# A change to a kernel

A Trainium2 kernel in Tile. Each change is traced through the code before it is run; then its result is given, and at the end why.

## The inputs

From the reference program:

~~~python
D_MODEL = 2048
BATCH = 1
SEQ = 256
DEPTH = 1
GDN_HEADS = 8
GDN_DK = D_MODEL // 16
GDN_DV = D_MODEL // GDN_HEADS
GDN_QK = GDN_HEADS * GDN_DK
GDN_V = GDN_HEADS * GDN_DV
CONV_WIDTH = 4
RET_HEADS = 8
RET_DK = D_MODEL // 16
RET_DV = D_MODEL // RET_HEADS
RET_QK = RET_HEADS * RET_DK
RET_V = RET_HEADS * RET_DV
ROPE_BASE = 10000.0
CHUNK = 64
D_FF = ((8 * D_MODEL // 3 + 255) // 256) * 256
EPS = 1e-6
IN_SPLITS = (2 * GDN_QK + GDN_V, GDN_V, GDN_HEADS, GDN_HEADS,
             RET_QK, RET_QK, RET_V, RET_V, D_MODEL, D_MODEL)
N_IN = sum(IN_SPLITS)
kernel_name = "hybrid_gdn_retention_gated_merge"
_drawn_inputs = setup_inputs
def setup_inputs(seed: int = 0) -> dict:
    key = jax.random.key(seed)
    ks = jax.random.split(key, 16)
    f32 = jnp.float32
    x = jax.random.normal(ks[0], (BATCH, SEQ, D_MODEL), f32)
    norm1_w = 1.0 + 0.02 * jax.random.normal(ks[1], (DEPTH, D_MODEL), f32)
    w_in = jax.random.normal(ks[2], (DEPTH, D_MODEL, N_IN), f32) * D_MODEL ** -0.5
    conv_w = jax.random.normal(ks[3], (DEPTH, CONV_WIDTH, 2 * GDN_QK + GDN_V), f32) * CONV_WIDTH ** -0.5
    a_log = jnp.log(jax.random.uniform(ks[4], (DEPTH, GDN_HEADS), f32, 1.0, 16.0))
    dt = jnp.exp(jax.random.uniform(ks[5], (DEPTH, GDN_HEADS), f32, float(np.log(1e-3)), float(np.log(1e-1))))
    dt_bias = dt + jnp.log(-jnp.expm1(-dt))
    gdn_norm_w = 1.0 + 0.02 * jax.random.normal(ks[6], (DEPTH, GDN_DV), f32)
    ret_norm_w = 1.0 + 0.02 * jax.random.normal(ks[7], (DEPTH, RET_V), f32)
    w_out = jax.random.normal(ks[8], (DEPTH, D_MODEL, D_MODEL), f32) * D_MODEL ** -0.5
    norm2_w = 1.0 + 0.02 * jax.random.normal(ks[9], (DEPTH, D_MODEL), f32)
    w_gate = jax.random.normal(ks[10], (DEPTH, D_MODEL, D_FF), f32) * D_MODEL ** -0.5
    w_up = jax.random.normal(ks[11], (DEPTH, D_MODEL, D_FF), f32) * D_MODEL ** -0.5
    w_down = jax.random.normal(ks[12], (DEPTH, D_FF, D_MODEL), f32) * D_FF ** -0.5
    norm_f_w = 1.0 + 0.02 * jax.random.normal(ks[13], (D_MODEL,), f32)
    return {"x": x, "norm1_w": norm1_w, "w_in": w_in, "conv_w": conv_w, "a_log": a_log,
            "dt_bias": dt_bias, "gdn_norm_w": gdn_norm_w, "ret_norm_w": ret_norm_w,
            "w_out": w_out, "norm2_w": norm2_w, "w_gate": w_gate, "w_up": w_up,
            "w_down": w_down, "norm_f_w": norm_f_w}
def setup_inputs(seed=0):
    import zlib
    import numpy as np
    out = dict(_drawn_inputs(seed))
    spreads = {}
    factors = {'norm1_w': 3.097,
     'gdn_norm_w': 26.863,
     'ret_norm_w': 26.787,
     'norm2_w': 12.971,
     'norm_f_w': 7.703}
    for name, (base, spread) in spreads.items():
        noise = np.random.default_rng([zlib.crc32(name.encode()), seed]).standard_normal(out[name].shape)
        drawn = base * np.exp(spread * noise) if base else spread * noise
        out[name] = __import__('jax').numpy.asarray(drawn.astype(out[name].dtype))
    for name, factor in factors.items():
        out[name] = (out[name] * factor).astype(out[name].dtype)
    return out
~~~

## The kernel

This version passes the check below. Parts that the changes do not touch are left out, as marked.

~~~python
from contextlib import ExitStack
import concourse.bass as bass
import concourse.tile as tile
from concourse import mybir
from concourse._compat import with_exitstack
F32 = mybir.dt.float32
F32R = mybir.dt.float32r
AF = mybir.ActivationFunctionType
ALU = mybir.AluOpType
P = 128
D = 2048
KT = D // P
S = 256
NC = S // P
EPS = 1e-6
FF = 5632
FT = FF // P
DK = 128
NBLK = 4
NWARM = 10
HOLD = 2
RAWB, HIB, LOB, T1B, T2B, AHEAD = 3, 3, 3, 7, 3, 1
PARTS = [(0, 15), (15, 30), (30, 44)]
C_ID, C_U, C_L = 0, 128, 256
C_IC = 384
C_MK = C_IC + 32
C_COS = C_MK + 5 * 32
C_SIN = C_COS + S
C_END = C_SIN + S
@with_exitstack
def kernel_body(
    ctx: ExitStack, tc: tile.TileContext,
    xT, wab, wqk, wtm, wout, wgate, wup, wdown,
    w1, w2, wf, convw, alog, dtb, gnw, rnw, cst, dmat, out,
):
    nc = tc.nc
    V, A_, PE, G = nc.vector, nc.scalar, nc.tensor, nc.gpsimd
    PSUM = bass.MemoryType.PSUM
    con = ctx.enter_context(tc.tile_pool(name="con", bufs=1))
    wts = ctx.enter_context(tc.tile_pool(name="wts", bufs=2))
    act = ctx.enter_context(tc.tile_pool(name="act", bufs=1))
    pp = ctx.enter_context(tc.tile_pool(name="pp", bufs=4, space=PSUM))
    mx = ctx.enter_context(tc.tile_pool(name="mx", bufs=4, space=PSUM))
    def ps_mix(name):
        return mx.tile([P, 512], F32, tag="mx", name=name)
    units = []
    loaded = []
    events = {}
    done = [0]
    def load_next(pieces=1, before=lambda q: None):
        if len(loaded) >= len(units):
            return
        src, n, name, _ = units[len(loaded)]
        raw = wts.tile([P, 2048], F32, tag="raw", name=f"raw_{name}", bufs=RAWB)
        hi = wts.tile([P, 2048], F32R, tag="hi", name=f"hi_{name}", bufs=HIB)
        lo = wts.tile([P, 2048], F32R, tag="lo", name=f"lo_{name}", bufs=LOB)
        for q in range(pieces):
            r = slice(q * n // pieces, (q + 1) * n // pieces)
            before(q)
            nc.sync.dma_start(raw[:, r], src[:, r])
            A_.activation(hi[:, r], raw[:, r], AF.Copy)
            V.tensor_tensor(out=lo[:, r], in0=raw[:, r], in1=hi[:, r].bitcast(F32), op=ALU.subtract)
        loaded.append((hi, lo))
    def after(n, fn):
        events.setdefault(done[0] + n, []).append(fn)
    def chain(gen):
        def step():
            try:
                next(gen)
            except StopIteration:
                return
            after(1, step)
        step()
    def run_units(ahead=AHEAD):
        while done[0] < len(units):
            i = done[0]
            while len(loaded) < min(len(units), i + 1 + ahead):
                load_next()
            hi, lo = loaded[i]
            loaded[i] = None
            done[0] += 1
            units[i][3](hi, lo)
            for fn in events.pop(done[0], []):
                fn()
    def flush():
        while events:
            done[0] += 1
            for fn in events.pop(done[0], []):
                fn()
    def feature_major(src, nk, ah, al, name, evac):
        def compute(hi, lo):
            ps = pp.tile([P, 512], F32, tag="pp", name=f"ps_{name}")
            o = ps[:, :S]
            g = nk if name != units[0][2] or ah is not uh else 4
            for k0 in range(0, nk, g):
                for k in range(k0, k0 + g):
                    PE.matmul(o, hi[:, k * P:(k + 1) * P], ah[:, k, :], start=(k == 0), stop=False)
                    PE.matmul(o, hi[:, k * P:(k + 1) * P], al[:, k, :], start=False, stop=False)
                for k in range(k0, k0 + g):
                    PE.matmul(o, lo[:, k * P:(k + 1) * P], ah[:, k, :], start=False, stop=(k == nk - 1))
            evac(o)
        units.append((src, nk * P, name, compute))
    def token_major(blk, uh, ul, name, evac):
        pst = []
        def part(kg):
            def compute(hi, lo):
                if kg == 0:
                    pst.extend(pp.tile([P, 512], F32, tag="pp", name=f"ps_{name}_{c}") for c in range(NC))
                for c in range(NC):
                    for j in range(4):
                        k = kg * 4 + j
                        w = hi[:, j * 512:(j + 1) * 512]
                        PE.matmul(pst[c], uh[:, k, c * P:(c + 1) * P], w, start=(k == 0), stop=False)
                        PE.matmul(pst[c], ul[:, k, c * P:(c + 1) * P], w, start=False, stop=False)
                for c in range(NC):
                    for j in range(4):
                        k = kg * 4 + j
                        PE.matmul(pst[c], uh[:, k, c * P:(c + 1) * P], lo[:, j * 512:(j + 1) * 512],
                                  start=False, stop=(k == KT - 1))
                if kg == 3:
                    evac(pst)
            return compute
        for kg in range(4):
            units.append((wtm[blk, kg], 2048, f"{name}_{kg}", part(kg)))
    w1s = con.tile([P, KT], F32, name="w1s")
    cs = con.tile([P, C_END], F32, name="cs")
    ident = cs[:, C_ID:C_ID + P]
    uincl = cs[:, C_U:C_U + P]
    lstr = cs[:, C_L:C_L + P]
    ones = con.tile([P, P], F32, name="ones")
    V.memset(ones, 1.0)
    wz = wts.tile([P, 2048], F32R, tag="lo", name="wz", bufs=LOB)
    V.memset(wz[:, 0:512].bitcast(F32), 0.0)
    A_.activation(wz[:, 512:1024], wz[:, 0:512].bitcast(F32), AF.Copy)
    pz = mx.tile([P, 512], F32, tag="mx", name="pz")
    for i in range(NWARM):
        PE.matmul(pz, wz[:, 512:640], wz[:, 512:1024], start=True, stop=True)
    mhalf = con.tile([P, 16], F32, name="mhalf")
    V.memset(mhalf, -0.5)
    rstd_t = con.tile([P, NC], F32, name="rstd_t")
    rstd_b = con.tile([P, S], F32, name="rstd_b")
    cosr = cs[:, C_COS:C_COS + S]
    sinr = cs[:, C_SIN:C_SIN + S]
    Ei = con.tile([P, NBLK, 4, P], F32, name="Ei")
    beta = con.tile([P, NC, 8], F32, name="beta")
    eg = con.tile([P, NC, 8], F32, name="eg")
    neg = con.tile([P, NC, 8], F32, name="neg")
    el = con.tile([P, NC, 8], F32, name="el")
    def rms_scale(ss, r, name):
        t = con.tile([P, NC], F32, tag="rms_t", name=f"rms_{name}")
        V.tensor_scalar(out=t, in0=ss, scalar1=1.0 / D, scalar2=EPS, op0=ALU.mult, op1=ALU.add)
        G.tensor_tensor(out=r, in0=t, in1=mhalf[:, :NC], op=ALU.pow)
        pb = ps_mix(f"rb_{name}")
        dg = con.tile([P, NC, P], F32, tag="rms_d", name=f"dg_{name}")
        for c in range(NC):
            V.tensor_scalar(out=dg[:, c], in0=ident, scalar1=r[:, c:c + 1], scalar2=None, op0=ALU.mult)
            PE.matmul(pb[:, c * P:(c + 1) * P], ones, dg[:, c], start=True, stop=True)
        return pb
    uh = act.tile([P, KT, S], F32R, tag="a0", name="uh")
    ul = act.tile([P, KT, S], F32R, tag="a1", name="ul")
    xs = act.tile([P, KT, S], F32, tag="a2", name="xs")
    xq = act.tile([P, KT, S], F32, tag="a3", name="xq")
    mm = []
    mix = tc.tile_pool(name="mix", bufs=1)
    mixp = mix.__enter__()
    def t1(name, n=S):
        return mixp.tile([P, 260], F32, tag="t1", name=name, bufs=T1B)[:, :n]
    def t2(name):
        return mixp.tile([P, 512], F32, tag="t2", name=name, bufs=T2B)
    def mt(shape, tag, name, dt=F32):
        return mixp.tile(shape, dt, tag=tag, name=name)
    cvw = mixp.tile([P, 32, 4], F32, name="cvw")
    gws = mixp.tile([P, S], F32, name="gws")
    def flat(t):
        return t.rearrange("p a b -> p (a b)")
    def v4(ps, n=P):
        return ps[:, :4 * n].rearrange("p (a b) -> p a b", a=4)
    def cb4(off, n):
        return cs[:, off:off + n].unsqueeze(1).to_broadcast([P, 4, n])
    def conv_unit(b, i, name, dst, then):
        def evac(o):
            if done[0] <= HOLD + 1:
                after(HOLD + 1 - done[0], lambda: finish(o))
            else:
                finish(o)
        def finish(o):
            cb = t1(f"cb_{name}", S + 3)
            G.memset(cb[:, 0:3], 0.0)
            V.tensor_tensor(out=cb[:, 3:], in0=o, in1=rstd_b, op=ALU.mult)
            cv = t1(f"cv_{name}")
            w = cvw[:, b * 8 + i]
            A_.activation(cv, cb[:, 0:S], AF.Copy, scale=w[:, 0:1])
            for j in range(1, 4):
                V.scalar_tensor_tensor(out=cv, in0=cb[:, j:j + S], scalar=w[:, j:j + 1], in1=cv,
                                       op0=ALU.mult, op1=ALU.add)
            sg = t1(f"sg_{name}")
            A_.activation(sg, cv, AF.Sigmoid)
            d = dst()
            V.tensor_tensor(out=d, in0=cv, in1=sg, op=ALU.mult)
            then(d)
        feature_major(wqk[b * 12 + i], KT, uh, ul, name, evac)
    def block(b):
        hs = slice(2 * b, 2 * b + 2)
        T = {}
        def norms(kind, src):
            ps = ps_mix(f"pss_{kind}{b}")
            for p in range(4):
                c, h = p // 2, p % 2
                PE.transpose(out=ps[:, p * P:(p + 1) * P], in_=src[:, h, c * P:(c + 1) * P], identity=ident)
            s0 = mt([P, NC, 2], f"s0{kind}", f"s0_{kind}{b}")
            for p in range(4):
                A_.activation(t1(f"jn_{kind}{b}{p}", P), ps[:, p * P:(p + 1) * P], AF.Square,
                              accum_out=s0[:, p // 2, p % 2:p % 2 + 1])
            ss = mt([P, NC, 2], f"ss{kind}", f"sse_{kind}{b}")
            V.tensor_scalar(out=ss, in0=s0, scalar1=EPS, scalar2=None, op0=ALU.add)
            r = mt([P, NC, 2], f"r{kind}", f"r_{kind}{b}")
            G.tensor_tensor(out=r, in0=ss, in1=mhalf[:, 0:4].rearrange("p (c h) -> p c h", c=NC), op=ALU.pow)
            return ss, r, ps
        def prefetch():
            T["sc"] = mt([P, 2, 3 * P], "sc", f"sc_{b}")
            nc.scalar.dma_start(T["sc"], dmat[b])
            T["rws"] = mt([P, 512], "rws", f"rws_{b}")
            nc.scalar.dma_start(T["rws"], rnw[:, b * 512:(b + 1) * 512])
        def head_dst(kind, h):
            def dst():
                if h == 0:
                    T[kind] = mt([P, 2, S], kind + "T", f"{kind}T_{b}")
                return T[kind][:, h]
            return dst
        def head_then(nxt=None, wait=1):
            def then(d):
                if nxt:
                    after(wait, nxt)
            return then
        def triangle():
# ... lines 236 to 281 left out
            MT = T["MT"] = mt([P, 4, P], "MT", f"MT_{b}")
# ... lines 283 to 285 left out
            Q = mt([P, 4, 32], "Pc", f"Q_{b}")
# ... lines 287 to 298 left out
            R = mt([P, 4, 32], "R", f"R_{b}")
            RT = mt([P, 4, 32], "RT", f"RT_{b}")
# ... lines 301 to 324 left out
            oa = T["oa"] = mt([P, NC, 512], "oa", f"oa_{b}")
            def two(name, lhs, rhs):
                ps = ps_mix(f"{name}_{b}")
                for h in range(2):
                    PE.matmul(ps[:, h * S:(h + 1) * S], lhs(h), rhs(h), start=True, stop=True)
                return ps
# ... lines 331 to 389 left out
        def v_then(h, d):
            def then(vt):
                T[f"vt{h}{d}"] = vt
                if d == 1:
                    after(2 if b == 0 and h == 0 else 1, lambda: v_tokens(h))
            return then
        def v_tokens(h):
            if h == 0:
                T["vs"] = mt([P, 2, NC, S], "vs", f"vs_{b}")
            pv = ps_mix(f"pv_{b}_{h}")
            for d in range(2):
                for c in range(NC):
                    PE.transpose(out=pv[:, c * S + d * P:c * S + (d + 1) * P], in_=T[f"vt{h}{d}"][:, c * P:(c + 1) * P],
                                 identity=ident)
            for c in range(NC):
                A_.activation(T["vs"][:, h, c], pv[:, c * S:(c + 1) * S], AF.Copy, scale=T["nk"][:, c, h:h + 1])
            T[f"v{h}"] = True
        def rot_evac(i):
            def evac(o):
                if i == 0:
                    T["rot"] = mt([P, 4, S], "rv", f"rot_{b}")
                ra = t1(f"ra_{b}_{i}")
                rb_ = t1(f"rb_{b}_{i}")
                V.tensor_tensor(out=ra, in0=o, in1=cosr, op=ALU.mult)
                V.tensor_tensor(out=rb_[0:64], in0=o[64:128], in1=sinr[64:128], op=ALU.mult)
                V.tensor_tensor(out=rb_[64:128], in0=o[0:64], in1=sinr[0:64], op=ALU.mult)
                V.tensor_tensor(out=T["rot"][:, i], in0=ra, in1=rb_, op=ALU.add)
                if i == 3:
                    after(1, scores)
            return evac
        def scores():
            rot = T["rot"]
            sc = T["sc"]
            for h in range(2):
                ps = ps_mix(f"psc_{b}_{h}")
                PE.matmul(ps[:, 0:S], rot[:, h, 0:P], rot[:, 2 + h], start=True, stop=True)
                PE.matmul(ps[:, S:S + P], rot[:, h, P:S], rot[:, 2 + h, P:S], start=True, stop=True)
                V.tensor_tensor(out=sc[:, h], in0=ps[:, 0:3 * P], in1=sc[:, h], op=ALU.mult)
        def rv_evac(pst):
            vr = T["vr"] = mt([P, NC, 512], "rv", f"vr_{b}")
            for c in range(NC):
                A_.activation(vr[:, c], pst[c], AF.Copy, scale=rstd_t[:, c:c + 1])
            after(1, retention)
        def retention():
# ... lines 434 to 455 left out
            for c in range(NC):
# ... lines 457 to 460 left out
                V.tensor_tensor(out=ob[:, c], in0=ob[:, c], in1=T["rws"], op=ALU.mult)
        def gate_evac(i, which, silu):
            def evac(pst):
                o = T[which]
                for c in range(NC):
                    sg = t2(f"gs_{b}_{i}_{c}")
                    A_.activation(sg, pst[c], AF.Sigmoid, scale=rstd_t[:, c:c + 1])
                    if silu:
                        V.scalar_tensor_tensor(out=sg, in0=pst[c], scalar=rstd_t[:, c:c + 1], in1=sg,
                                               op0=ALU.mult, op1=ALU.mult)
                    V.tensor_tensor(out=o[:, c], in0=o[:, c], in1=sg, op=ALU.mult)
                    if i == 3:
                        V.tensor_tensor(out=o[:, c], in0=o[:, c], in1=T["ob"][:, c], op=ALU.add)
                if i == 3:
                    if b == NBLK - 1:
                        merge(0)
                        merge(1)
                    else:
                        after(1, lambda: merge(0))
                        after(1, lambda: merge(1))
            return evac
        def merge(j):
            oa = T["oa"]
            if not mm:
                mm.append(act.tile([P, KT, S], F32R, tag="a2", name="mh"))
                mm.append(act.tile([P, KT, S], F32R, tag="a3", name="ml"))
# ... lines 487 to 509 left out
        for i, (which, silu) in enumerate((("ob", True), ("ob", False), ("oa", True), ("oa", False))):
# ... lines 511 to 514 left out
    def x_part(q):
        r = slice(4 * q, 4 * q + 4)
        nc.sync.dma_start(xs[:, r], xT[:, r])
        for k in range(4 * q, 4 * q + 4):
            A_.activation(uh[:, k], xs[:, k], AF.Copy, scale=w1s[:, k:k + 1])
            V.scalar_tensor_tensor(out=ul[:, k], in0=xs[:, k], scalar=w1s[:, k:k + 1],
                                   in1=uh[:, k].bitcast(F32), op0=ALU.mult, op1=ALU.subtract)
# ... lines 522 to 539 left out
        V.tensor_reduce(out=sx, in_=xq.rearrange("p k t -> p t k"), axis=mybir.AxisListType.X, op=ALU.add)
# ... lines 541 to 545 left out
        V.tensor_tensor(out=cosr, in0=cosr, in1=rstd_b, op=ALU.mult)
        V.tensor_tensor(out=sinr, in0=sinr, in1=rstd_b, op=ALU.mult)
    def decay():
# ... lines 549 to 551 left out
        V.tensor_tensor(out=wl, in0=wabs, in1=wh.bitcast(F32), op=ALU.subtract)
# ... lines 553 to 564 left out
        for c in range(NC):
            V.tensor_scalar(out=ab[:, c], in0=pab[:, c * 16:(c + 1) * 16], scalar1=rstd_t[:, c:c + 1],
                            scalar2=None, op0=ALU.mult)
        av = mt([P, NC, 8], "av", "av")
        V.tensor_tensor(out=av, in0=ab[:, :, 8:16], in1=dt8.unsqueeze(1).to_broadcast([P, NC, 8]), op=ALU.add)
        A_.activation(beta, ab[:, :, 0:8], AF.Sigmoid)
        ea = mt([P, 8], "ea", "ea")
        A_.activation(ea, al8, AF.Exp)
        tabs = mt([P, NC, 8], "tabs", "tabs")
        A_.activation(tabs, av, AF.Abs)
        tex = mt([P, NC, 8], "tex", "tex")
        A_.activation(tex, tabs, AF.Exp, scale=-1.0)
        tln = mt([P, NC, 8], "tln", "tln")
        A_.activation(tln, tex, AF.Ln, bias=1.0)
        sp = mt([P, NC, 8], "sp", "sp")
        V.scalar_tensor_tensor(out=sp, in0=av, scalar=0.0, in1=tln, op0=ALU.max, op1=ALU.add)
        gt = mt([P, NC, 8], "gt", "gt")
        V.scalar_tensor_tensor(out=gt, in0=sp, scalar=-1.0, in1=ea.unsqueeze(1).to_broadcast([P, NC, 8]),
                               op0=ALU.mult, op1=ALU.mult)
        gflat = gt.rearrange("p c h -> p (c h)")
        yield
        pe_ = ps_mix("pe")
        PE.matmul(pe_[:, 0:16], uincl, gflat, start=True, stop=True)
        PE.matmul(pe_[:, 16:32], lstr, gflat, start=True, stop=True)
        A_.activation(eg.rearrange("p c h -> p (c h)"), pe_[:, 0:16], AF.Exp)
        A_.activation(el.rearrange("p c h -> p (c h)"), pe_[:, 16:32], AF.Exp)
        V.tensor_scalar(out=neg, in0=eg, scalar1=-1.0, scalar2=None, op0=ALU.mult)
        for b in range(NBLK):
            pd = ps_mix(f"pd_{b}")
            lg = v4(t2(f"lg_{b}"))
            for p in range(4):
                c, h = p // 2, 2 * b + p % 2
                V.tensor_scalar(out=lg[:, p], in0=lstr, scalar1=gt[:, c, h:h + 1], scalar2=None, op0=ALU.mult)
                PE.matmul(pd[:, p * P:(p + 1) * P], lg[:, p], uincl, start=True, stop=True)
            A_.activation(Ei[:, b].rearrange("p a b -> p (a b)"), pd, AF.Exp)
            V.tensor_tensor(out=Ei[:, b], in0=Ei[:, b], in1=uincl.unsqueeze(1).to_broadcast([P, 4, P]), op=ALU.mult)
    events.setdefault(HOLD + 1, []).insert(0, lambda: (input_norm(), after(1, lambda: chain(decay()))))
    run_units()
    flush()
    mix.__exit__(None, None, None)
    units.clear()
    loaded.clear()
    events.clear()
    done[0] = 0
    mh, ml = mm
    with tc.tile_pool(name="ffn", bufs=1) as ffn:
        hT = ffn.tile([P, KT, S], F32, name="hT")
        for q in range(2):
            nc.scalar.dma_start(hT[:, 8 * q:8 * q + 8], xT[:, 8 * q:8 * q + 8])
        w2s = ffn.tile([P, KT], F32, name="w2s")
        nc.scalar.dma_start(w2s, w2)
        wfs = ffn.tile([P, KT], F32, name="wfs")
        nc.scalar.dma_start(wfs, wf)
        hh = act.tile([P, KT, S], F32R, tag="a0", name="hh")
        hl = act.tile([P, KT, S], F32R, tag="a1", name="hl")
        rb2 = ffn.tile([P, S], F32, name="rb2")
        accs = [ffn.tile([P, S], F32, name=f"acc{i}") for i in range(2)]
        def t1(name):
            return ffn.tile([P, S], F32, tag="t1", name=name, bufs=6)
        def add_square(acc, src, first, name):
            if first:
                A_.activation(acc, src, AF.Square)
            else:
                s2 = t1(f"s2_{name}")
                A_.activation(s2, src, AF.Square)
                V.tensor_tensor(out=acc, in0=acc, in1=s2, op=ALU.add)
        def token_norm(acc, dst, name):
            ps = ps_mix(f"ss_{name}")
            for c in range(NC):
                PE.matmul(ps[:, c:c + 1], acc[:, c * P:(c + 1) * P], ones[:, 0:1], start=True, stop=True)
            r = con.tile([P, NC], F32, tag="rms_r", name=f"rmsr_{name}")
            pb = rms_scale(ps[:, :NC], r, name)
            if dst is not None:
                V.tensor_copy(dst, pb[:, :S])
            return pb
        def wo_evac(f):
            def evac(o):
                V.tensor_tensor(out=hT[:, f], in0=o, in1=hT[:, f], op=ALU.add)
                A_.activation(hh[:, f], hT[:, f], AF.Copy, scale=w2s[:, f:f + 1])
                V.scalar_tensor_tensor(out=hl[:, f], in0=hT[:, f], scalar=w2s[:, f:f + 1],
                                       in1=hh[:, f].bitcast(F32), op0=ALU.mult, op1=ALU.subtract)
                add_square(accs[0], hT[:, f], f == 0, f"wo{f}")
                if f == KT - 1:
                    after(1, lambda: token_norm(accs[0], rb2, "n2"))
            return evac
        pend = {}
        def gate_ev(f):
            def evac(o):
                pend[f] = o
            return evac
        def up_ev(f, fh, fl, j):
            def evac(o):
                gs = t1(f"gs{f}")
                V.tensor_tensor(out=gs, in0=pend.pop(f), in1=rb2, op=ALU.mult)
                sg = t1(f"sg{f}")
                A_.activation(sg, gs, AF.Sigmoid)
                V.tensor_tensor(out=gs, in0=gs, in1=sg, op=ALU.mult)
                us = t1(f"us{f}")
                V.tensor_tensor(out=us, in0=o, in1=rb2, op=ALU.mult)
                V.tensor_tensor(out=us, in0=us, in1=gs, op=ALU.mult)
                A_.activation(fh[:, j], us, AF.Copy)
                V.tensor_tensor(out=fl[:, j], in0=us, in1=fh[:, j].bitcast(F32), op=ALU.subtract)
            return evac
        def down_ev(f, last):
            def evac(o):
                V.tensor_tensor(out=hT[:, f], in0=o, in1=hT[:, f], op=ALU.add)
                if last:
                    add_square(accs[1], hT[:, f], f == 0, f"wd{f}")
                    A_.activation(hT[:, f], hT[:, f], AF.Copy, scale=wfs[:, f:f + 1])
            return evac
        for f in range(KT):
            feature_major(wout[f], KT, mh, ml, f"wo{f}", wo_evac(f))
        for pi, (k0, k1) in enumerate(PARTS):
            pool = act if pi == 1 else ffn
            fh = pool.tile([P, 15, S], F32R, tag="a2", name=f"fh{pi}")
            fl = pool.tile([P, 15, S], F32R, tag="a3", name=f"fl{pi}")
            for f in range(k0, k1):
                feature_major(wgate[f], KT, hh, hl, f"wg{f}", gate_ev(f))
                feature_major(wup[f], KT, hh, hl, f"wu{f}", up_ev(f, fh, fl, f - k0))
            for f in range(KT):
                feature_major(wdown[f, :, k0 * P:k1 * P], k1 - k0, fh, fl, f"wd{pi}_{f}",
                              down_ev(f, pi == len(PARTS) - 1))
        run_units()
        flush()
        pb = token_norm(accs[1], None, "nf")
        for q in range(8):
            r = slice(2 * q, 2 * q + 2)
            V.tensor_tensor(out=hT[:, r], in0=hT[:, r], in1=pb[:, :S].unsqueeze(1).to_broadcast([P, 2, S]),
                            op=ALU.mult)
            nc.sync.dma_start(out[:, r], hT[:, r])
def _constants():
    import numpy as np
    i = np.arange(P)
    cst = np.zeros((P, C_END), np.float32)
    cst[:, C_ID:C_ID + P] = np.eye(P)
    cst[:, C_U:C_U + P] = i[:, None] <= i[None, :]
    cst[:, C_L:C_L + P] = i[:, None] > i[None, :]
    r, j = (i % 32)[:, None], np.arange(32)[None, :]
    cst[:, C_IC:C_IC + 32] = r == j
    def level(r, j, s):
        return (r // (2 * s) == j // (2 * s)) & ((r // s) % 2 == 1) & ((j // s) % 2 == 0)
    cst[:, C_MK:C_MK + 32] = level(j, r, 1)
    for lv in range(1, 5):
        cst[:, C_MK + 32 * lv:C_MK + 32 * lv + 32] = level(r, j, 1 << lv)
    inv = (np.float32(10000.0) ** (-np.arange(0, DK, 2, dtype=np.float32) / np.float32(DK))).astype(np.float32)
    ang = (np.arange(S, dtype=np.float32)[None, :] * inv[:, None]).astype(np.float32).astype(np.float64)
    cst[:64, C_COS:C_COS + S] = np.cos(ang)
    cst[64:, C_COS:C_COS + S] = np.cos(ang)
    cst[:64, C_SIN:C_SIN + S] = np.sin(ang)
    cst[64:, C_SIN:C_SIN + S] = -np.sin(ang)
    lg = np.log1p(-np.exp2(-5.0 - np.arange(8)))
    t = np.arange(S)
    dist = t[None, :] - t[:, None]
    dm = np.where(dist >= 0, np.exp(np.maximum(dist, 0)[None] * lg[:, None, None]), 0.0) * DK ** -0.5
    dm = np.concatenate([dm[:, :P, :], dm[:, P:, P:]], axis=2)
    dm = dm.reshape(NBLK, 2, P, 3 * P).transpose(0, 2, 1, 3)
    return cst, np.ascontiguousarray(dm.astype(np.float32))
def kernel(**inputs):
    import numpy as np
    import concourse.bacc as bacc
    from concourse.bass_utils import run_bass_kernel_spmd
    a = {n: np.asarray(v) for n, v in inputs.items()}
    x, w_in = a["x"][0], a["w_in"][0]
    f32 = np.float32
    def cols(w, idx):
        k, n = w.shape[0] // P, w.shape[1] // P
        t = w.reshape(k, P, n, P).transpose(2, 1, 0, 3).reshape(n, P, k * P)
        return t if idx is None else t[idx]
    def vec(w):
        return np.ascontiguousarray(w.reshape(-1, P).T)
    def rep(w):
        return np.broadcast_to(w.reshape(1, -1), (P, w.size))
    gdn = [[8 + 2 * b, 9 + 2 * b, 2 * b, 2 * b + 1] + [16 + 4 * b + j for j in range(4)] for b in range(NBLK)]
    ret = [[8 + 2 * b, 9 + 2 * b, 2 * b, 2 * b + 1] for b in range(NBLK)]
    tg = cols(w_in[:, :4096], None)
    tr = cols(w_in[:, 6160:8208], None)
    wqk = np.concatenate([np.concatenate([tg[gdn[b]], tr[ret[b]]]) for b in range(NBLK)])
    wtm = []
    for b in range(NBLK):
        for o in (8208, 10256, 14352, 4096, 12304):
            w = w_in[:, o + 512 * b:o + 512 * (b + 1)]
            wtm.append(w.reshape(4, 4, P, 512).transpose(0, 2, 1, 3).reshape(4, P, 2048))
    wab = w_in[:, 6144:6160].reshape(KT, P, 16).transpose(1, 0, 2)
    conv = a["conv_w"][0].T.reshape(32, P, 4)[sum(gdn, [])].transpose(1, 0, 2)
    cst, dmat = _constants()
    ops = dict(
        xT=x.T.reshape(KT, P, S).transpose(1, 0, 2), wab=wab, wqk=wqk, wtm=np.stack(wtm),
        wout=cols(a["w_out"][0], None), wgate=cols(a["w_gate"][0], None), wup=cols(a["w_up"][0], None),
        wdown=cols(a["w_down"][0], None), w1=vec(a["norm1_w"]), w2=vec(a["norm2_w"]), wf=vec(a["norm_f_w"]),
        convw=conv, alog=rep(a["a_log"]), dtb=rep(a["dt_bias"]), gnw=rep(a["gdn_norm_w"]),
        rnw=rep(a["ret_norm_w"]), cst=cst, dmat=dmat,
    )
    nc = bacc.Bacc("TRN2", target_bir_lowering=False, num_devices=1)
    arrays, args = {}, []
    for name, v in ops.items():
        v = np.ascontiguousarray(v)
        arrays[f"in_{name}_dram"] = v
        args.append(nc.dram_tensor(f"in_{name}_dram", v.shape, mybir.dt.from_np(v.dtype), kind="ExternalInput").ap())
    args.append(nc.dram_tensor("out_0_dram", (P, KT, S), F32, kind="ExternalOutput").ap())
    with tile.TileContext(nc) as tc:
        kernel_body(tc, *args)
    r = run_bass_kernel_spmd(nc, [arrays], core_ids=[0])
    o = np.asarray(r.results[0]["out_0_dram"])
    return np.ascontiguousarray(o.transpose(2, 1, 0).reshape(1, S, D)).astype(f32, copy=False)
~~~

## The check

Each version is built for the chip and then run in the instruction-level simulator with its race detector on. The run must end, and the outputs must be finite and agree with the reference within bounds. A version can fail by a data race, a semaphore race, a deadlock, NaN or inf, wrong values, a read of memory that it has not written, or a refusal by the build. The simulator fills memory that was never written with NaN and refuses most reads of bytes that still belong to an earlier tile. Tile gives a tile its slot at its first write; tiles of one tag take their slots in the order in which the code first writes them, while other ready work may be reordered; a deadlock over slots is found when the kernel is built.

## Change 1, to the kernel above

~~~diff
--- before.py
+++ after.py
@@ -19,8 +19,15 @@
 NBLK = 4
 NWARM = 10
 HOLD = 2
-RAWB, HIB, LOB, T1B, T2B, AHEAD = 3, 3, 3, 7, 3, 1
-PARTS = [(0, 15), (15, 30), (30, 44)]
+PAIR = 0
+DLY = 0
+LEAD0, LEAD, TAIL = 2, 1, 2
+WBUFS = dict(raw=4, hi=3, lo=2)
+MORE = ('raw',)
+T1B, T2B, AHEAD, F1B = 7, 3, 1, 4
+PARTS = [(0, 11, 1), (11, 22, 2), (22, 33, 2), (33, 44, 2)]
+STD = [f for k0, k1, n in PARTS for f in range(k0 + 4 * n, k1)]
+SGRP = [k0 + 4 * g for k0, _, n in PARTS for g in range(n)]
 C_ID, C_U, C_L = 0, 128, 256
 C_IC = 384
 C_MK = C_IC + 32
@@ -30,7 +37,7 @@
 @with_exitstack
 def kernel_body(
     ctx: ExitStack, tc: tile.TileContext,
-    xT, wab, wqk, wtm, wout, wgate, wup, wdown,
+    xT, wab, wqk, wtm, wout, wgate, wup, wst, wdown,
     w1, w2, wf, convw, alog, dtb, gnw, rnw, cst, dmat, out,
 ):
     nc = tc.nc
@@ -47,13 +54,25 @@
     loaded = []
     events = {}
     done = [0]
+    more = {}
+    def wtile(tag, name, dt=F32R):
+        bufs = WBUFS[tag]
+        if tag in more:
+            pool, n = more[tag]
+            n[0] += 1
+            if n[0] % (bufs + 1) == 0:
+                return pool.tile([P, 2048], dt, tag=tag, name=f"{tag}_{name}")
+        return wts.tile([P, 2048], dt, tag=tag, name=f"{tag}_{name}", bufs=bufs)
     def load_next(pieces=1, before=lambda q: None):
         if len(loaded) >= len(units):
             return
         src, n, name, _ = units[len(loaded)]
-        raw = wts.tile([P, 2048], F32, tag="raw", name=f"raw_{name}", bufs=RAWB)
-        hi = wts.tile([P, 2048], F32R, tag="hi", name=f"hi_{name}", bufs=HIB)
-        lo = wts.tile([P, 2048], F32R, tag="lo", name=f"lo_{name}", bufs=LOB)
+        if n == PAIR:
+            loaded.append(load_pair(src, name))
+            return
+        raw = wtile("raw", name, F32)
+        hi = wtile("hi", name)
+        lo = wtile("lo", name)
         for q in range(pieces):
             r = slice(q * n // pieces, (q + 1) * n // pieces)
             before(q)
@@ -61,6 +80,18 @@
             A_.activation(hi[:, r], raw[:, r], AF.Copy)
             V.tensor_tensor(out=lo[:, r], in0=raw[:, r], in1=hi[:, r].bitcast(F32), op=ALU.subtract)
         loaded.append((hi, lo))
+    def load_pair(src, name):
+        raw = wtile("raw", name, F32)
+        rv = raw.rearrange("p (s n) -> p s n", s=8)
+        nc.sync.dma_start(raw[:, 0:1024], src)
+        V.tensor_tensor(out=rv[:, 4:6], in0=rv[:, 0:1].to_broadcast([P, 2, 256]), in1=rv[:, 1:3], op=ALU.subtract)
+        V.tensor_tensor(out=rv[:, 6], in0=rv[:, 2], in1=rv[:, 4], op=ALU.subtract)
+        V.tensor_tensor(out=rv[:, 7], in0=rv[:, 3], in1=rv[:, 6], op=ALU.subtract)
+        hi = wtile("hi", name)
+        A_.activation(hi[:, 0:1792], raw[:, 256:2048], AF.Copy)
+        lo = wtile("lo", name)
+        V.tensor_tensor(out=lo[:, 0:1792], in0=raw[:, 256:2048], in1=hi[:, 0:1792].bitcast(F32), op=ALU.subtract)
+        return hi, lo
     def after(n, fn):
         events.setdefault(done[0] + n, []).append(fn)
     def chain(gen):
@@ -129,7 +160,7 @@
     lstr = cs[:, C_L:C_L + P]
     ones = con.tile([P, P], F32, name="ones")
     V.memset(ones, 1.0)
-    wz = wts.tile([P, 2048], F32R, tag="lo", name="wz", bufs=LOB)
+    wz = wts.tile([P, 2048], F32R, tag="lo", name="wz", bufs=WBUFS["lo"])
     V.memset(wz[:, 0:512].bitcast(F32), 0.0)
     A_.activation(wz[:, 512:1024], wz[:, 0:512].bitcast(F32), AF.Copy)
     pz = mx.tile([P, 512], F32, tag="mx", name="pz")
@@ -137,15 +168,8 @@
         PE.matmul(pz, wz[:, 512:640], wz[:, 512:1024], start=True, stop=True)
     mhalf = con.tile([P, 16], F32, name="mhalf")
     V.memset(mhalf, -0.5)
-    rstd_t = con.tile([P, NC], F32, name="rstd_t")
-    rstd_b = con.tile([P, S], F32, name="rstd_b")
     cosr = cs[:, C_COS:C_COS + S]
     sinr = cs[:, C_SIN:C_SIN + S]
-    Ei = con.tile([P, NBLK, 4, P], F32, name="Ei")
-    beta = con.tile([P, NC, 8], F32, name="beta")
-    eg = con.tile([P, NC, 8], F32, name="eg")
-    neg = con.tile([P, NC, 8], F32, name="neg")
-    el = con.tile([P, NC, 8], F32, name="el")
     def rms_scale(ss, r, name):
         t = con.tile([P, NC], F32, tag="rms_t", name=f"rms_{name}")
         V.tensor_scalar(out=t, in0=ss, scalar1=1.0 / D, scalar2=EPS, op0=ALU.mult, op1=ALU.add)
@@ -169,6 +193,13 @@
         return mixp.tile([P, 512], F32, tag="t2", name=name, bufs=T2B)
     def mt(shape, tag, name, dt=F32):
         return mixp.tile(shape, dt, tag=tag, name=name)
+    rstd_t = mixp.tile([P, NC], F32, name="rstd_t")
+    rstd_b = mixp.tile([P, S], F32, name="rstd_b")
+    Ei = mixp.tile([P, NBLK, 4, P], F32, name="Ei")
+    beta = mixp.tile([P, NC, 8], F32, name="beta")
+    eg = mixp.tile([P, NC, 8], F32, name="eg")
+    neg = mixp.tile([P, NC, 8], F32, name="neg")
+    el = mixp.tile([P, NC, 8], F32, name="el")
     cvw = mixp.tile([P, 32, 4], F32, name="cvw")
     gws = mixp.tile([P, S], F32, name="gws")
     def flat(t):
@@ -608,6 +639,8 @@
     done[0] = 0
     mh, ml = mm
     with tc.tile_pool(name="ffn", bufs=1) as ffn:
+        for tag in MORE:
+            more[tag] = ffn, [0]
         hT = ffn.tile([P, KT, S], F32, name="hT")
         for q in range(2):
             nc.scalar.dma_start(hT[:, 8 * q:8 * q + 8], xT[:, 8 * q:8 * q + 8])
@@ -617,10 +650,13 @@
         nc.scalar.dma_start(wfs, wf)
         hh = act.tile([P, KT, S], F32R, tag="a0", name="hh")
         hl = act.tile([P, KT, S], F32R, tag="a1", name="hl")
+        sh = act.tile([P, KT // 2, 4, P], F32R, tag="a2", name="sh")
+        sl = act.tile([P, KT // 2, 4, P], F32R, tag="a3", name="sl")
         rb2 = ffn.tile([P, S], F32, name="rb2")
-        accs = [ffn.tile([P, S], F32, name=f"acc{i}") for i in range(2)]
+        rt2 = ffn.tile([P, NC], F32, name="rt2")
+        accs = [ffn.tile([P, S], F32, tag="acc", name="acc0")]
         def t1(name):
-            return ffn.tile([P, S], F32, tag="t1", name=name, bufs=6)
+            return ffn.tile([P, S], F32, tag="t1", name=name, bufs=F1B)
         def add_square(acc, src, first, name):
             if first:
                 A_.activation(acc, src, AF.Square)
@@ -628,65 +664,206 @@
                 s2 = t1(f"s2_{name}")
                 A_.activation(s2, src, AF.Square)
                 V.tensor_tensor(out=acc, in0=acc, in1=s2, op=ALU.add)
-        def token_norm(acc, dst, name):
+        def token_norm(acc, r, name):
             ps = ps_mix(f"ss_{name}")
             for c in range(NC):
                 PE.matmul(ps[:, c:c + 1], acc[:, c * P:(c + 1) * P], ones[:, 0:1], start=True, stop=True)
-            r = con.tile([P, NC], F32, tag="rms_r", name=f"rmsr_{name}")
-            pb = rms_scale(ps[:, :NC], r, name)
-            if dst is not None:
-                V.tensor_copy(dst, pb[:, :S])
-            return pb
+            return rms_scale(ps[:, :NC], r, name)
+        def norm2():
+            pb = token_norm(accs[0], rt2, "n2")
+            V.tensor_copy(rb2, pb[:, :S])
+        hw = {}
         def wo_evac(f):
             def evac(o):
                 V.tensor_tensor(out=hT[:, f], in0=o, in1=hT[:, f], op=ALU.add)
-                A_.activation(hh[:, f], hT[:, f], AF.Copy, scale=w2s[:, f:f + 1])
-                V.scalar_tensor_tensor(out=hl[:, f], in0=hT[:, f], scalar=w2s[:, f:f + 1],
-                                       in1=hh[:, f].bitcast(F32), op0=ALU.mult, op1=ALU.subtract)
+                q, j = f // 4, f % 4
+                if j == 0:
+                    hw[q] = (ffn.tile([P, 5, S], F32, tag="Z", name=f"hw{q}") if q % 2 else
+                             ffn.tile([P, 4, S], F32, tag="sg", name=f"hw{q}", bufs=2))
+                w = hw[q][:, j]
+                A_.activation(w, hT[:, f], AF.Copy, scale=w2s[:, f:f + 1])
+                A_.activation(hh[:, f], w, AF.Copy)
+                V.tensor_tensor(out=hl[:, f], in0=w, in1=hh[:, f].bitcast(F32), op=ALU.subtract)
                 add_square(accs[0], hT[:, f], f == 0, f"wo{f}")
+                if j == 3:
+                    after(1, lambda: token_sums(q))
                 if f == KT - 1:
-                    after(1, lambda: token_norm(accs[0], rb2, "n2"))
+                    after(1, norm2)
             return evac
+        def token_sums(q):
+            A = hw[q][:, 0:4].rearrange("p (a b) t -> p a b t", a=2)
+            sm = ffn.tile([P, 2, 4, P], F32, tag="sg", name=f"sm{q}", bufs=2)
+            a11, a21, a12, a22 = A[:, :, 0, 0:P], A[:, :, 0, P:S], A[:, :, 1, 0:P], A[:, :, 1, P:S]
+            V.tensor_tensor(out=sm[:, :, 0], in0=a21, in1=a22, op=ALU.add)
+            V.tensor_tensor(out=sm[:, :, 1], in0=sm[:, :, 0], in1=a11, op=ALU.subtract)
+            V.tensor_tensor(out=sm[:, :, 2], in0=a21, in1=a11, op=ALU.subtract)
+            V.tensor_tensor(out=sm[:, :, 3], in0=a12, in1=sm[:, :, 1], op=ALU.subtract)
+            r = slice(2 * q, 2 * q + 2)
+            fl4 = lambda t: t.rearrange("p a b t -> p (a b t)")
+            A_.activation(fl4(sh[:, r]), fl4(sm), AF.Copy)
+            V.tensor_tensor(out=fl4(sl[:, r]), in0=fl4(sm), in1=fl4(sh[:, r]).bitcast(F32), op=ALU.subtract)
+        def strassen(which, g, name, then):
+            T = []
+            def lhs(h):
+                def a(j, k, c):
+                    return (hh if h else hl)[:, 2 * j + k, c * P:(c + 1) * P]
+                def m(j, i):
+                    return (sh if h else sl)[:, j, i]
+                return (
+                    (lambda j: a(j, 0, 0), 0, 2, 0),
+                    (lambda j: a(j, 1, 0), 2, 0, 0),
+                    (lambda j: a(j, 1, 1), 6, 1, 0),
+                    (lambda j: m(j, 0), 3, 3, 0),
+                    (lambda j: m(j, 1), 5, 0, 1),
+                    (lambda j: m(j, 2), 4, 2, 1),
+                    (lambda j: m(j, 3), 1, 1, 1),
+                )
+            def part(j):
+                def compute(hi, lo):
+                    if j == 0:
+                        T.extend(ps_mix(f"pst_{name}_{i}") for i in range(4))
+                    for w, h in ((hi, True), (hi, False), (lo, True)):
+                        for op, slot, bank, half in lhs(h):
+                            PE.matmul(T[bank][:, half * S:(half + 1) * S], op(j), w[:, slot * 256:(slot + 1) * 256],
+                                      start=(j == 0 and w is hi and h and half == 0),
+                                      stop=(j == KT // 2 - 1 and w is lo), skip_group_check=True)
+                    if j == KT // 2 - 1:
+                        finish()
+                return compute
+            def finish():
+                Z = ffn.tile([P, 5, S], F32, tag="Z", name=f"Z_{name}")
+                s1 = t1(f"s1_{name}")
+                A_.activation(s1, T[2][:, 0:S], AF.Copy)
+                def two(t):
+                    return t.rearrange("p (a b) -> p a b", a=2)
+                V.tensor_tensor(out=Z[:, 0:2], in0=two(T[0]), in1=s1.unsqueeze(1).to_broadcast([P, 2, S]), op=ALU.add)
+                V.tensor_tensor(out=Z[:, 2], in0=T[2][:, S:], in1=Z[:, 1], op=ALU.add)
+                V.tensor_tensor(out=Z[:, 3:5], in0=T[3][:, 0:S].unsqueeze(1).to_broadcast([P, 2, S]), in1=Z[:, 1:3],
+                                op=ALU.add)
+                V.tensor_tensor(out=Z[:, 2:4], in0=two(T[1]), in1=Z[:, 2:4], op=ALU.add)
+                then((Z[:, 0:4:3], Z[:, 2:5:2]))
+            return [(wst[SGRP.index(g), which, j], PAIR, f"{name}_{j}", part(j)) for j in range(KT // 2)]
+        fhl = {}
+        downs, turns = [0], []
+        def get_f(pi):
+            if pi not in fhl:
+                k0, k1, _ = PARTS[pi]
+                fhl[pi] = [ffn.tile([P, k1 - k0, S], F32R, tag=t, name=f"{t}{pi}") for t in ("fh", "fl")]
+            return fhl[pi]
+        def strassen_group(pi, g):
+            H = {}
+            def gate_then(Z):
+                sg = H["sg"] = ffn.tile([P, 4, S], F32, tag="sg", name=f"sg_g{g}", bufs=2)
+                for c in range(NC):
+                    v = sg[:, 2 * c:2 * c + 2]
+                    A_.activation(v, Z[c], AF.Sigmoid, scale=rt2[:, c:c + 1])
+                    V.scalar_tensor_tensor(out=v, in0=Z[c], scalar=rt2[:, c:c + 1], in1=v, op0=ALU.mult, op1=ALU.mult)
+            def up_then(Z):
+                sg = H["sg"]
+                for c in range(NC):
+                    v = sg[:, 2 * c:2 * c + 2]
+                    V.scalar_tensor_tensor(out=v, in0=Z[c], scalar=rt2[:, c:c + 1], in1=v, op0=ALU.mult, op1=ALU.mult)
+                if downs[0] >= pi:
+                    after(1, turn)
+                else:
+                    turns.append(turn)
+            def turn():
+                fh, fl = get_f(pi)
+                for m in range(2):
+                    ps = pp.tile([P, 512], F32, tag="pp", name=f"ptr_g{g}_{m}")
+                    for i in range(2):
+                        f = (2 * m + i) * P
+                        for c in range(NC):
+                            PE.transpose(out=ps[:, i * S + c * P:i * S + (c + 1) * P],
+                                         in_=flat(H["sg"][:, 2 * c:2 * c + 2])[:, f:f + P], identity=ident)
+                    j = g - PARTS[pi][0] + 2 * m
+                    A_.activation(flat(fh[:, j:j + 2]), ps, AF.Copy)
+                    V.tensor_tensor(out=flat(fl[:, j:j + 2]), in0=ps, in1=flat(fh[:, j:j + 2]).bitcast(F32),
+                                    op=ALU.subtract)
+            return strassen(0, g, f"sg{g}", gate_then) + strassen(1, g, f"su{g}", up_then)
         pend = {}
         def gate_ev(f):
-            def evac(o):
-                pend[f] = o
-            return evac
-        def up_ev(f, fh, fl, j):
-            def evac(o):
-                gs = t1(f"gs{f}")
-                V.tensor_tensor(out=gs, in0=pend.pop(f), in1=rb2, op=ALU.mult)
+            def run(o):
+                gs = pend[f] = t1(f"gs{f}")
+                V.tensor_tensor(out=gs, in0=o, in1=rb2, op=ALU.mult)
                 sg = t1(f"sg{f}")
                 A_.activation(sg, gs, AF.Sigmoid)
                 V.tensor_tensor(out=gs, in0=gs, in1=sg, op=ALU.mult)
+            return lambda o: after(DLY, lambda: run(o))
+        def up_ev(pi, f):
+            def run(o):
+                fh, fl = get_f(pi)
+                j = f - PARTS[pi][0]
                 us = t1(f"us{f}")
                 V.tensor_tensor(out=us, in0=o, in1=rb2, op=ALU.mult)
-                V.tensor_tensor(out=us, in0=us, in1=gs, op=ALU.mult)
+                V.tensor_tensor(out=us, in0=us, in1=pend.pop(f), op=ALU.mult)
                 A_.activation(fh[:, j], us, AF.Copy)
                 V.tensor_tensor(out=fl[:, j], in0=us, in1=fh[:, j].bitcast(F32), op=ALU.subtract)
-            return evac
-        def down_ev(f, last):
-            def evac(o):
+            return lambda o: after(0 if f == PARTS[pi][1] - 1 else DLY, lambda: run(o))
+        def down_ev(pi, f):
+            last = pi == len(PARTS) - 1
+            def run(o):
                 V.tensor_tensor(out=hT[:, f], in0=o, in1=hT[:, f], op=ALU.add)
                 if last:
+                    if f == 0:
+                        accs.append(ffn.tile([P, S], F32, tag="acc", name="acc1"))
                     add_square(accs[1], hT[:, f], f == 0, f"wd{f}")
                     A_.activation(hT[:, f], hT[:, f], AF.Copy, scale=wfs[:, f:f + 1])
-            return evac
+                if f == KT - 1:
+                    downs[0] += 1
+                    for fn in turns:
+                        after(1, fn)
+                    turns.clear()
+            return lambda o: after(0 if last and f == KT - 1 else DLY, lambda: run(o))
+        def listed(make):
+            n = len(units)
+            make()
+            got = units[n:]
+            del units[n:]
+            return got
+        def spread(main, other, lead=1, tail=0):
+            out, k = [], 0
+            span = max(len(main) - lead - tail, 1)
+            for i, u in enumerate(main):
+                out.append(u)
+                upto = min(len(other), max(0, (i + 1 - lead) * len(other) // span)) if i + 1 > lead else 0
+                while k < upto:
+                    out.append(other[k])
+                    k += 1
+            return out + other[k:]
         for f in range(KT):
             feature_major(wout[f], KT, mh, ml, f"wo{f}", wo_evac(f))
-        for pi, (k0, k1) in enumerate(PARTS):
-            pool = act if pi == 1 else ffn
-            fh = pool.tile([P, 15, S], F32R, tag="a2", name=f"fh{pi}")
-            fl = pool.tile([P, 15, S], F32R, tag="a3", name=f"fl{pi}")
-            for f in range(k0, k1):
-                feature_major(wgate[f], KT, hh, hl, f"wg{f}", gate_ev(f))
-                feature_major(wup[f], KT, hh, hl, f"wu{f}", up_ev(f, fh, fl, f - k0))
+        def plain(pi):
+            k0, k1, n = PARTS[pi]
+            for f in range(k0 + 4 * n, k1):
+                i = STD.index(f)
+                feature_major(wgate[i], KT, hh, hl, f"wg{f}", gate_ev(f))
+                feature_major(wup[i], KT, hh, hl, f"wu{f}", up_ev(pi, f))
+        def down(pi):
+            k0, k1, _ = PARTS[pi]
             for f in range(KT):
-                feature_major(wdown[f, :, k0 * P:k1 * P], k1 - k0, fh, fl, f"wd{pi}_{f}",
-                              down_ev(f, pi == len(PARTS) - 1))
+                def late(f=f):
+                    n = len(units)
+                    feature_major(wdown[f, :, k0 * P:k1 * P], k1 - k0, Late(pi, 0), Late(pi, 1), f"wd{pi}_{f}",
+                                  down_ev(pi, f))
+                late()
+        class Late:
+            def __init__(self, pi, i):
+                self.pi, self.i = pi, i
+            def __getitem__(self, r):
+                return fhl[self.pi][self.i][r]
+        def groups(pi):
+            k0, _, n = PARTS[pi]
+            return sum((strassen_group(pi, k0 + 4 * g) for g in range(n)), [])
+        units.extend(spread(listed(lambda: plain(0)), groups(0), LEAD0, TAIL))
+        for pi in range(1, len(PARTS)):
+            main = listed(lambda: down(pi - 1)) + listed(lambda: plain(pi))
+            units.extend(spread(main, groups(pi), LEAD, TAIL))
+        down(len(PARTS) - 1)
         run_units()
         flush()
-        pb = token_norm(accs[1], None, "nf")
+        rtf = ffn.tile([P, NC], F32, name="rtf")
+        pb = token_norm(accs[1], rtf, "nf")
         for q in range(8):
             r = slice(2 * q, 2 * q + 2)
             V.tensor_tensor(out=hT[:, r], in0=hT[:, r], in1=pb[:, :S].unsqueeze(1).to_broadcast([P, 2, S]),
@@ -730,6 +907,10 @@
         k, n = w.shape[0] // P, w.shape[1] // P
         t = w.reshape(k, P, n, P).transpose(2, 1, 0, 3).reshape(n, P, k * P)
         return t if idx is None else t[idx]
+    def pairs(w):
+        t = np.stack([w[:, g * P:g * P + 512] for g in SGRP], axis=1).reshape(KT // 2, 2, P, len(SGRP), 2, 256)
+        t = np.stack([t[:, i, :, :, j] for i, j in ((0, 1), (0, 0), (1, 1), (1, 0))], axis=3)
+        return t.transpose(2, 0, 1, 3, 4).reshape(len(SGRP), KT // 2, P, 1024)
     def vec(w):
         return np.ascontiguousarray(w.reshape(-1, P).T)
     def rep(w):
@@ -749,7 +930,8 @@
     cst, dmat = _constants()
     ops = dict(
         xT=x.T.reshape(KT, P, S).transpose(1, 0, 2), wab=wab, wqk=wqk, wtm=np.stack(wtm),
-        wout=cols(a["w_out"][0], None), wgate=cols(a["w_gate"][0], None), wup=cols(a["w_up"][0], None),
+        wout=cols(a["w_out"][0], None), wgate=cols(a["w_gate"][0], STD), wup=cols(a["w_up"][0], STD),
+        wst=np.stack([pairs(a["w_gate"][0]), pairs(a["w_up"][0])], axis=1),
         wdown=cols(a["w_down"][0], None), w1=vec(a["norm1_w"]), w2=vec(a["norm2_w"]), wf=vec(a["norm_f_w"]),
         convw=conv, alog=rep(a["a_log"]), dtb=rep(a["dt_bias"]), gnw=rep(a["gdn_norm_w"]),
         rnw=rep(a["ret_norm_w"]), cst=cst, dmat=dmat,
~~~

### Trace

1. The diff, hunk by hunk.
   - Constants: raw/hi/lo depths go from 3/3/3 to 4/3/2. `PARTS` becomes four parts of 11 with group counts 1,2,2,2.
   - `wtile`, with every fifth `raw` in `ffn` once `more` is set, and `load_pair`, which forms weight combinations.
   - `rstd_t`, `rstd_b`, `Ei`, `beta`, `eg`, `neg` and `el` move from `con` to `mixp`.
   - FFN: `sh`/`sl` on tags a2/a3, `rt2`, tag `acc`, tags `Z` and `sg`, four `t1`.
   - `wo_evac`, `token_sums`, `strassen` on four `mx` banks, `turn` on `pp`, `after(DLY)`, `spread`, `Late`.
   - Host: `pairs`, `wst`, and the `STD` subset of gate and up.

2. Host layout. `SGRP` = [0,11,15,22,26,33,37]; `STD` has 7+3+3+3 = 16 entries, used through `STD.index(f)`. In `pairs`, the (2048,7,512) stack reshapes to (8,2,128,7,2,256). The selection order gives B12, B11, B22, B21, and the result is (7,8,128,1024). Stacking at axis 1 matches `wst[SGRP.index(g), which, j]`. The argument `wst` sits between `wup` and `wdown` in both lists.

3. Weight combinations. `rv[:,4:6]` = B12-B11, B12-B22. `rv[:,6]` = B22-B12+B11; `rv[:,7]` = B21 minus that. `hi` takes raw columns 256:2048, so slots 0..6 are B11, B22, B21, T1, -T3, T2, -T4. All 1792 columns copied were written, and the highest read is slot 6, ending at 1792. Correct.

4. Token combinations. In `token_sums`, with token half as row and k parity as column: sm0 = S1, sm1 = S2, sm2 = -S3, sm3 = S4. `sh[:, r]` covers pairs 2q and 2q+1, which are k = 4q..4q+3, agreeing with `2 * j + k` in `a`.

5. Products and recombination. Bank 2 holds P1 and (-S3)(-T3)=P7; bank 0 P2 and P6; bank 1 -P4 and P3; bank 3 P5. `finish`: Z0=P1+P2, Z1=P1+P6, Z2=P1+P6+P7, then Z3=Z1+P5, Z4=Z2+P5, then Z2-=P4 and Z3+=P3. These are the four right blocks. The pairs passed on are (0,3) for token half 0 and (2,4) for half 1. Each vector operation has one PSUM input. `Z[:,3:5]` and `Z[:,1:3]` are disjoint.

6. Do the start flags destroy a half? Only half 0 at j=0 with `w is hi and h` starts, and in `lhs` half 0 of each bank precedes half 1. The Trainium skill's PSUM page says the first start clears bits for the whole bank, and a later matmul without it overwrites where the bit is clear. So half 1 overwrites once, then both accumulate. Footprint is 512 fp32, one bank. That is the sanctioned idiom with disjoint columns.

7. Are four `mx` banks enough? `norm2` takes two mx tiles at done=17. `plain(0)` has 14 units, span 10, 16 group units; the first group unit comes after main index 2, at done=20. Only one group product is live at a time, and `turn` uses `pp`. The final norm runs after the units. No circular demand.

8. Is rb2 there before the first gate evacuation? After wo15, done=16, so events[17] holds `token_sums(3)` and `norm2`. The first gate unit appends its run to the same list afterwards, before the pop. All sums and rb2/rt2 are traced before their readers. `after(0)` is only called from inside a compute, so no key is left behind and `flush` ends.

9. Tag a2: `mh` is read by wo0..wo15, yet `sh` is first written after wo4. Can this lock? The `sh` write must wait for the last wo15 matmul. Meanwhile sm0 holds one `sg` slot and hw2 the other, so sm1 waits, hw1 stays live, and hw3 (tag Z, one slot) waits at f=12. Does wo15 depend on any of these? Its evacuation adds PSUM into `hT` first, which frees pp. `add_square` reads `hT`, not `w`; the weight tiles use other tags. So wo13..wo15 can run as ready work. Then mh/ml free, sh/sl take sm0, sm1 fills, hw1 frees, and hw3 fills. First-write order in sg is hw0, sm0, hw2, sm1, sm2, sm3; each later one needs only earlier releases. The chain stalls but is acyclic.

10. fh/fl, one slot per tag. Part 1: main is 16 downs + 6 plain = 22, span 19, 32 group units. The first group ends at i=10, before the downs finish, so `turn` is parked. Down 15 makes `downs`=1 and schedules it one unit on. The second group's gate ends at i=15 and takes the second sg slot. Its up ends at i=19, `turn` runs after i=20, and down(1) follows i=21. Part 0: the group ends at i=11, turn after 12, down after 13. fh1 is thus first written after every fh0 read is traced, and fh is complete before its down units. Parts 2 and 3 repeat this with downs 2 and 3.

11. `turn`: flat blocks f=0,128,256,384 land at `i*S + c*P`, giving features by tokens; j = g-k0+2m. Part 0 fills 0..3 and plain fills 4..10; part 1 fills 0..7 and 8..10. `Late` resolves at compute time, nk=11 gives one pass, and `ah is not uh` holds.

12. `t1` with four slots: the pending gs, its sg, possibly s1, and us. Short readers release the others. `acc1` follows the release of acc0 by norm2's matmuls. `raw` in `ffn` is single but freed by its own split. In the FFN phase `lo`=2 with `AHEAD`=1 needs units i and i+1 only.

13. Space in the FFN phase, in bytes per partition. con: 64+4352+512+64+32+1024 = 6048. wts: 9*8192 = 73728. act: 65536. ffn: hT 16384, w2s/wfs 128, rb2 1024, rt2 and rtf 64, acc 1024, t1 4096, Z 5120, sg 8192, fh/fl 22528, raw 8192 = 66752. Total 212064, against about 208 KiB in the Trainium skill's SBUF page: about 750 to spare. A con tile in the left-out lines could eat into this; none is visible. In the mix phase the moved tiles change pool without changing the sum.

14. Moved names: all are allocated before the closures run. The FFN uses none of the moved names; its `rb2`, `rt2`, `ones`, `ident` and `mhalf` are not in `mixp`. decay, input_norm, retention and merge are partly left out; their new placement needs no edit that can be seen.

15. Numerics: operands keep the hi/lo split with three products, and the sums are split after being formed in fp32. The extra cancellation is modest.

16. Weighing: no certain fault appears. The riskiest access is the early write of `sh` over `mh`'s slot, closed because the `hT` add and the matmuls through wo15 never wait on `w` or `sm`. The narrow space margin comes second. The forecast is a pass.

Verdict before the run: it passes the check (chance of passing: 82 in 100).

### Result

The version passed the check.

## Why change 1 passed

A near version read memory that it had not written, or went out of bounds:

~~~text
RuntimeError: Attempt to read data for sbuf tensor rb2_7653 (id: 834) accessed memory that's potentially conflicting with
  - cb_v003_6206 (line 177, id: 681)
  - ra_3_0_6585 (line 177, id: 719)
  - M64_3_6906 (line 177, id: 743)
  - jk_3_0_1_7223 (line 177, 
~~~

From that version to this one (the hunks that bear on the fault; 15 others are left out):

~~~diff
--- before.py
+++ after.py
@@ -20,8 +20,13 @@
 NWARM = 10
 HOLD = 2
-RAWB, HIB, LOB, T1B, T2B, AHEAD = 3, 3, 3, 7, 3, 1
-PARTS = [(0, 12, 1), (12, 24, 1), (24, 36, 1), (36, 44, 1)]
+PAIR = 0
+DLY = 0
+LEAD0, LEAD, TAIL = 2, 1, 2
+WBUFS = dict(raw=4, hi=3, lo=2)
+MORE = ('raw',)
+T1B, T2B, AHEAD, F1B = 7, 3, 1, 4
+PARTS = [(0, 11, 1), (11, 22, 2), (22, 33, 2), (33, 44, 2)]
 STD = [f for k0, k1, n in PARTS for f in range(k0 + 4 * n, k1)]
-SGRP = [k0 // 4 + g for k0, _, n in PARTS for g in range(n)]
+SGRP = [k0 + 4 * g for k0, _, n in PARTS for g in range(n)]
 C_ID, C_U, C_L = 0, 128, 256
 C_IC = 384
@@ -762,5 +784,5 @@
         pend = {}
         def gate_ev(f):
-            def evac(o):
+            def run(o):
                 gs = pend[f] = t1(f"gs{f}")
                 V.tensor_tensor(out=gs, in0=o, in1=rb2, op=ALU.mult)
@@ -768,7 +790,7 @@
                 A_.activation(sg, gs, AF.Sigmoid)
                 V.tensor_tensor(out=gs, in0=gs, in1=sg, op=ALU.mult)
-            return evac
+            return lambda o: after(DLY, lambda: run(o))
         def up_ev(pi, f):
-            def evac(o):
+            def run(o):
                 fh, fl = get_f(pi)
                 j = f - PARTS[pi][0]
~~~

The weakest point is the first read of `rb2`. `wo_evac(15)` runs at done 16 and books `norm2` under `events[17]`. The next unit, the gate product of feature 4, raises `done[0]` to 17. `run_units` calls `units[i][3](hi, lo)` before `events.pop(done[0], [])`, so its evacuation is traced ahead of `norm2`.

In the near version `gate_ev` returned `evac`, which read `rb2` at once, inside that call. `norm2` had not yet written the tile. The message fits: a read of `rb2` in bytes still belonging to `cb_v003`, `ra_3_0`, `M64_3` and other tiles of the closed mix phase. It does not print the reading instruction, but the traced order leaves this one as the first.

This version returns `lambda o: after(DLY, lambda: run(o))`. With `DLY = 0` the run is appended to `events[17]` behind `norm2` and popped in the same trip. The zero delay moves the read past the compute call, and list order does the rest.

The kernel before the change was safe because `gate_ev` only stored the PSUM tile, and `up_ev` first read `rb2` at done 18.

The deciding rule is in the check: a version fails by a read of memory that it has not written, so a tile's write must be traced before its read. The message shows the refusal. A chip run of the near version was not run; the read would have no write ahead of it there either.

The trace in hindsight. The forecast was right. Step 8 decided it: it placed `norm2` in `events[17]`, the gate's run behind it in the same list, and the pop after both, which is exactly the order that the near version lacked. Recounted without difference: 16 `STD` features, the first group unit at done 20, group ends at i=10 and i=19 in part 1, and 212064 bytes with about 750 to spare. Step 13 rested partly on left-out lines that might hold another `con` tile, and step 14 on left-out bodies; the pass settles both for this build. It also settles the slot chain of step 9, which finished without deadlock. Step 15 was a judgement without figures; the values stayed within bounds.

To carry over. When a change makes an evacuation callback read a tile that a deferred event writes, check whether the callback runs inside the unit's compute or from the event list, and which entry of that list comes first.
